# A change to a kernel

A Trainium2 kernel in Tile. Each change is traced through the code before it is run; then its result is given, and at the end why.

## The inputs

From the reference program:

~~~python
D_MODEL = 1024
BATCH = 1
SEQ = 512
DEPTH = 2
ROPE_THETA = 10000.0
NORM_EPS = 1e-6
Q_BLOCK = 128
NEG_INF = -1e30
N_BRANCHES = 3
DIFF_HEADS = 4
DIFF_HEAD_DIM = 64
DIFF_V_DIM = 2 * DIFF_HEAD_DIM
DIFF_WIDTH = DIFF_HEADS * DIFF_V_DIM
DIL_PATTERNS = ((128, 1), (512, 4), (2048, 16))
DIL_HEADS = 4
DIL_HEAD_DIM = 64
DIL_WIDTH = DIL_HEADS * DIL_HEAD_DIM
MLA_HEADS = 8
MLA_NOPE_DIM = 64
MLA_ROPE_DIM = 32
MLA_V_DIM = 64
MLA_Q_LORA = 768
MLA_KV_LORA = 256
MLA_WIDTH = MLA_HEADS * MLA_V_DIM
MLP_HIDDEN = 4 * D_MODEL
IN_COLS = (2 * DIFF_HEADS * 2 * DIFF_HEAD_DIM + DIFF_WIDTH
           + len(DIL_PATTERNS) * 3 * DIL_HEADS * DIL_HEAD_DIM
           + MLA_Q_LORA + MLA_KV_LORA + MLA_ROPE_DIM
           + N_BRANCHES * D_MODEL)
kernel_name = "hybrid_gated_diff_dilated_mla_encoder"
_drawn_inputs = setup_inputs
def setup_inputs(seed: int = 0) -> dict:
    key = jax.random.key(seed)
    ks = jax.random.split(key, 20)
    def nrm(k, shape, fan_in):
        return jax.random.normal(k, shape, jnp.float32) * (fan_in ** -0.5)
    def gain(k, shape):
        return 1.0 + 0.05 * jax.random.normal(k, shape, jnp.float32)
    return {
        "x": jax.random.normal(ks[0], (BATCH, SEQ, D_MODEL), jnp.float32),
        "w_in": nrm(ks[1], (DEPTH, D_MODEL, IN_COLS), D_MODEL),
        "b_gate": 0.01 * jax.random.normal(ks[2], (DEPTH, N_BRANCHES, D_MODEL), jnp.float32),
        "g_mix": gain(ks[3], (DEPTH, D_MODEL)),
        "diff_lambda": 0.1 * jax.random.normal(ks[4], (DEPTH, 4, DIFF_HEAD_DIM), jnp.float32),
        "g_diff": gain(ks[5], (DEPTH, DIFF_V_DIM)),
        "g_cq": gain(ks[6], (DEPTH, MLA_Q_LORA)),
        "g_ckv": gain(ks[7], (DEPTH, MLA_KV_LORA)),
        "w_uq": nrm(ks[8], (DEPTH, MLA_Q_LORA, MLA_HEADS * (MLA_NOPE_DIM + MLA_ROPE_DIM)), MLA_Q_LORA),
        "w_ukv": nrm(ks[9], (DEPTH, MLA_KV_LORA, MLA_HEADS * (MLA_NOPE_DIM + MLA_V_DIM)), MLA_KV_LORA),
        "w_o_diff": nrm(ks[10], (DEPTH, DIFF_WIDTH, D_MODEL), DIFF_WIDTH),
        "w_o_dil": nrm(ks[11], (DEPTH, DIL_WIDTH, D_MODEL), DIL_WIDTH),
        "w_o_mla": nrm(ks[12], (DEPTH, MLA_WIDTH, D_MODEL), MLA_WIDTH),
        "w_out": nrm(ks[13], (DEPTH, D_MODEL, D_MODEL), D_MODEL),
        "g_mlp": gain(ks[14], (DEPTH, D_MODEL)),
        "w_up": nrm(ks[15], (DEPTH, D_MODEL, MLP_HIDDEN), D_MODEL),
        "w_down": nrm(ks[16], (DEPTH, MLP_HIDDEN, D_MODEL), MLP_HIDDEN),
        "g_final": gain(ks[17], (D_MODEL,)),
    }
def setup_inputs(seed=0):
    import zlib
    import numpy as np
    out = dict(_drawn_inputs(seed))
    spreads = {}
    factors = {'b_gate': 8.0, 'g_cq': 8.0, 'g_ckv': 8.0}
    for name, (base, spread) in spreads.items():
        noise = np.random.default_rng([zlib.crc32(name.encode()), seed]).standard_normal(out[name].shape)
        drawn = base * np.exp(spread * noise) if base else spread * noise
        out[name] = jnp.asarray(drawn.astype(out[name].dtype))
    for name, factor in factors.items():
        out[name] = (out[name] * factor).astype(out[name].dtype)
    return out
~~~

## The kernel

This version passes the check below.

~~~python
import math
from contextlib import ExitStack
import concourse.bass as bass
import concourse.tile as tile
from concourse import mybir
from concourse._compat import with_exitstack
from concourse.masks import make_identity
F32 = mybir.dt.float32
F32R = mybir.dt.float32r
I32 = mybir.dt.int32
AF = mybir.ActivationFunctionType
OP = mybir.AluOpType
AX = mybir.AxisListType
PSUM = bass.MemoryType.PSUM
DRAM = bass.MemoryType.DRAM
S = 512
DM = 1024
KD = DM // 128
NL = 2
EPS = 1e-6
NEG = -1e30
LAY = {}
_o = 0
for _n, _w in ([("dq", 512), ("dk", 512), ("dv", 512)]
               + [(f"{t}{g}", 256) for g in range(3) for t in "qkv"]
               + [("cq", 768), ("ckv", 256), ("kr", 32)]
               + [(f"gate{i}", 1024) for i in range(3)]):
    LAY[_n] = _o
    _o += _w
IN_COLS = _o
def MARK(nc):
    def f(label):
        i = nc.cur_bb.bb.instructions
        MARKS.append((i[-1].name if len(i) else "", label))
    return f
MARKS = []
SEQS = ("mq0 mq1 mq2 dv0 mq3 du0 g20 g21 g22 g23",
        "du1 g24 y20 g25 y21 dv1 y22 g26 du2 y23 g27 y24 du3 y25 y26 y27 bv0 bv1 bs0 bo00 g00 g01",
        "bo01 g02 g03 y00 bv2 bs1 y01 g04 y02 bo10 g05 y03 g06 y04 bo11 g07 y05 y06 y07 g10 g11 g12 g13",
        "g14 y10 g15 y11 g16 y12 g17 y13 y14 y15 y16 y17")
@with_exitstack
def trunk(ctx, tc, x, w_in, b_gate, g_mix, diff_lambda, g_diff, g_cq, g_ckv, w_uq, w_ukv,
          w_o_diff, w_o_dil, w_o_mla, w_out, g_mlp, w_up, w_down, g_final,
          c_rope, c_mrope, c_mask0, c_mask12, out, stop=None, dbg=None):
    nc = tc.nc
    ten, act, dve = nc.tensor, nc.scalar, nc.vector
    if not tc.info.flags.auto_bufs:
        ctx.enter_context(tc.manual_schedule())
    BB = {} if tc.info.flags.auto_bufs else dict(bufs=1)
    cst = ctx.enter_context(tc.tile_pool(name="cst", bufs=1))
    sb = ctx.enter_context(tc.tile_pool(name="sb", **BB))
    ps = ctx.enter_context(tc.tile_pool(name="ps", **BB, space=PSUM))
    dr = ctx.enter_context(tc.tile_pool(name="dr", bufs=1, space=DRAM))
    BUFS = dict(co=8, qk=6, om=4, rx=2, t=5, v=4, pt=3, p=4, raw=2, wh=2, wl=2)
    cnt = [0]
    FIX = dict(t=6,pt=3,qk=8)
    mark = MARK(nc)
    AB = tc.info.flags.auto_bufs
    def T(tag, shape=None, dt=F32):
        cnt[0] += 1
        if shape is None:
            shape = dict(t=[128, S], th=[128, S], o=[128, S], p=[128, S], pd=[128, 1024], raw=[128, 2048]).get(tag, [128, 2, S])
        return sb.tile(shape, dt, name=f"{tag}_{cnt[0]}", tag=tag, **({} if AB and tag not in FIX else dict(bufs=FIX[tag])))
    def H(tag):
        return T(tag, [128, 2, S], F32R)
    def small(n, dt=F32):
        cnt[0] += 1
        return sb.tile([128, n], dt, name=f"sm_{cnt[0]}", tag=f"sm{n}", **({} if AB else dict(bufs=4)))
    def P(tag, shape=(128, S)):
        cnt[0] += 1
        return ps.tile(list(shape), F32, name=f"ps_{tag}{cnt[0]}", tag=tag,
                       bufs=dict(mm=4, s=2, tp=1, av=1)[tag])
    def dma(dst, src):
        return nc.sync.dma_start(dst, src)
    def copy(dst, src, scale=1.0):
        return act.activation(dst, src, AF.Copy, scale=scale)
    big = cst.tile([128, 2824], F32, name="big")
    CR = big[:, 0:1024].rearrange("p (a n) -> p a n", a=2)
    R = big[:, 1024:1536]
    mask0 = big[:, 1536:2432]
    mask12 = big[:, 2432:2688].rearrange("p (g k) -> p g k", g=2)
    ident = big[:, 2688:2816]
    ones = big[:, 2816:2817]
    make_identity(nc, ident)
    dve.memset(ones, 1.0)
    dma(mask0, c_mask0)
    dma(mask12, c_mask12.rearrange("p (g k) -> p g k", g=2))
    def load(src, shape):
        n = 1
        for d in shape:
            n *= d
        r = T("raw")
        v = r[:, :n]
        if len(shape) == 2:
            v = v.rearrange("p (k n) -> p k n", n=shape[1])
        elif len(shape) == 3:
            v = v.rearrange("p (k a n) -> p k a n", a=shape[1], n=shape[2])
        nc.gpsimd.dma_start(v, src)
        return v
    def wview(w, k0, kc, c0, n):
        return w[k0 * 128:(k0 + kc) * 128, c0:c0 + n].rearrange("(k p) n -> p k n", p=128)
    def split(src, kc, n, pieces=None):
        wh = T("wh", [128, 1024], F32R)
        wl = T("wl", [128, 1024], F32R)
        if pieces is None:
            pieces = [(src, lambda w: w[:, :kc * n].rearrange("p (k n) -> p k n", n=n))]
        for s_, f in pieces:
            copy(f(wh), s_)
            dve.tensor_sub(f(wl), s_, f(wh))
        v = [w[:, :kc * n].rearrange("p (k n) -> p k n", n=n) for w in (wh, wl)]
        return v[0], v[1]
    def mm3(o, wh, wl, acts, c0=0, m=128, first=True, last=True, kw=0):
        n = len(acts)
        for k in range(n):
            lh = wh[:, kw + k, c0:c0 + m]
            ll = wl[:, kw + k, c0:c0 + m]
            ten.matmul(o, lh, acts[k][:, 0], start=first and k == 0, stop=False)
            ten.matmul(o, lh, acts[k][:, 1], start=False, stop=False)
            ten.matmul(o, ll, acts[k][:, 0], start=False, stop=last and k == n - 1)
    def hilo(dst, src):
        copy(dst[:, 0], src)
        dve.tensor_sub(dst[:, 1], src, dst[:, 0])
    def rsqrt(v, n):
        y = small(n, I32)
        dve.tensor_scalar(y, v.bitcast(I32), 1, None, op0=OP.arith_shift_right)
        f = small(n)
        dve.tensor_scalar(f.bitcast(I32), y, -1, 0x5f3759df, op0=OP.mult, op1=OP.add)
        for _ in range(3):
            t = small(n)
            dve.tensor_mul(t, f, f)
            dve.tensor_mul(t, t, v)
            dve.tensor_scalar(t, t, -0.5, 1.5, op0=OP.mult, op1=OP.add)
            g = small(n)
            dve.tensor_mul(g, f, t)
            f = g
        return f
    def token_sums(acc):
        p = P("tp")
        for j in range(4):
            ten.matmul(p[:, j:j + 1], acc[:, 128 * j:128 * j + 128], ones, start=True, stop=True)
        return p[:, 0:4]
    def spread(st):
        p = P("tp")
        for j in range(4):
            ten.transpose(p[:, 128 * j:128 * j + 128], st[:, j:j + 1].to_broadcast([128, 128]), ident)
        return p
    dcnt = [0]
    def dump(ap):
        if dbg is not None:
            dma(dbg[dcnt[0]], ap)
            dcnt[0] += 1
    xs = dr.tile([128, KD, S], F32, name="xs")
    hall = cst.tile([128, KD, 2, S], F32R, name="hall")
    h = [hall[:, k] for k in range(KD)]
    class Norm:
        def __init__(self, gvec):
            self.g = gvec
            self.acc = None
        def chunk(self, k, xk):
            self.split(k, xk)
            self.sq(xk)
        def split(self, k, xk):
            g = self.g[:, k:k + 1]
            copy(h[k][:, 0], xk, scale=g)
            dve.scalar_tensor_tensor(h[k][:, 1], xk, g, h[k][:, 0], OP.mult, OP.subtract)
        def sq(self, xk):
            if self.acc is None:
                self.acc = sb.tile([128, S], F32, name=f"acc{cnt[0]}", tag="acc", bufs=1)
                act.activation(self.acc, xk, AF.Square)
            else:
                t = T("t")
                act.activation(t, xk, AF.Square)
                dve.tensor_add(self.acc, self.acc, t)
        def stat(self, d, tag):
            p = token_sums(self.acc)
            v = small(4)
            dve.tensor_scalar(v, p, 1.0 / d, EPS, op0=OP.mult, op1=OP.add)
            y = rsqrt(v, 4)
            o = sb.tile([128, 4], F32, name=f"{tag}{cnt[0]}", tag=tag, bufs=2)
            dve.tensor_copy(o, y)
            return o
    def vec(src, n, tag):
        cnt[0] += 1
        t = sb.tile([128, n], F32, name=f"{tag}{cnt[0]}", tag=tag, bufs=2)
        dma(t, src.rearrange("(k p) -> p k", p=128))
        return t
    xr = x[0].rearrange("(p r) d -> r p d", r=4)
    xin = [T("v", [128, 2, S]) for _ in range(4)]
    for a in range(2):
        for r in range(4):
            dma(xin[r][:, a], xr[r][:, S * a:S * a + S])
    norm = Norm(vec(g_mix[0], KD, "gv"))
    xt = []
    for k in range(KD):
        p = P("mm")
        for r in range(4):
            ten.transpose(p[:, 128 * r:128 * r + 128], xin[r][:, k // 4, 128 * (k % 4):128 * (k % 4) + 128], ident)
        if k % 2 == 0:
            xp = T("co", [128, 2, S])
        xt.append(xp[:, k % 2])
        copy(xt[k], p)
        norm.split(k, xt[k])
    for k in range(KD):
        dma(xs[:, k], xt[k])
        norm.sq(xt[k])
    def layer(l, norm):
        mark("start")
        lam_init = 0.8 - 0.6 * math.exp(-0.3 * l)
        W = w_in[l]
        gcq = vec(g_cq[l], 6, "gcq")
        gckv = vec(g_ckv[l], 2, "gckv")
        gd = vec(g_diff[l], 1, "gd")
        dve.tensor_scalar(gd, gd, 1.0 - lam_init, None, op0=OP.mult)
        gmlp = vec(g_mlp[l], KD, "gv")
        bg = sb.tile([128, 3, KD], F32, name=f"bg{l}", tag="bg", bufs=2)
        dma(bg, b_gate[l].rearrange("i (k p) -> p i k", p=128))
        dve.tensor_scalar(bg, bg, 0.5, None, op0=OP.mult)
        dl = T("t")
        dma(dl[:, :256], bass.AP(tensor=diff_lambda.tensor, offset=diff_lambda.offset + l * 256,
                                 ap=[[0, 128], [1, 256]]))
        l2 = small(2)
        for i in range(2):
            dve.tensor_tensor_reduce(dl[:, 256 + 64 * i:320 + 64 * i], dl[:, 128 * i:128 * i + 64],
                                     dl[:, 128 * i + 64:128 * i + 128], 1.0, 0.0, OP.mult, OP.add,
                                     accum_out=l2[:, i:i + 1])
        le = small(2)
        act.activation(le, l2, AF.Exp)
        nlam = sb.tile([128, 1], F32, name=f"nlam{l}", tag="nlam", bufs=2)
        dve.tensor_sub(nlam, le[:, 1:2], le[:, 0:1])
        dve.tensor_scalar(nlam, nlam, -lam_init, None, op0=OP.add)
        Rt = norm.stat(DM, "Rt")
        rp = spread(Rt)
        dma(CR, c_rope.rearrange("p (a n) -> p a n", a=2))
        copy(R, rp)
        for a in range(2):
            dve.tensor_mul(CR[:, a], CR[:, a], rp)
        mark("lat")
        def latent(name, n, g):
            nk = n // 128
            raws = []
            nm = Norm(None)
            for c in range(0, n, 256):
                rw = load(wview(W, 0, 8, LAY[name] + c, 256), [8, 256])
                ct = T("qk", [128, 2, S])
                for i in range(2):
                    wh, wl = split(rw[:, :, 128 * i:128 * i + 128], 8, 128)
                    p = P("mm")
                    mm3(p, wh, wl, h)
                    copy(ct[:, i], p)
                    nm.sq(p)
                    raws.append(ct[:, i])
            pt = token_sums(nm.acc)
            r2 = small(4)
            dve.tensor_mul(r2, Rt, Rt)
            v = small(4)
            dve.tensor_mul(v, pt, r2)
            dve.tensor_scalar(v, v, 1.0 / n, EPS, op0=OP.mult, op1=OP.add)
            y = rsqrt(v, 4)
            f = small(4)
            dve.tensor_mul(f, y, Rt)
            fp = spread(f)
            res = []
            for k in range(nk):
                t = T("t")
                dve.scalar_tensor_tensor(t, raws[k], g[:, k:k + 1], fp, OP.mult, OP.mult)
                c = H("co")
                hilo(c, t)
                res.append(c)
            return res
        mark("ckv")
        ckv = latent("ckv", 256, gckv)
        mark("kr")
        mro = [T("t"), T("t")]
        for a in range(2):
            dma(mro[a], c_mrope[:, a * S:(a + 1) * S])
        rw = load(wview(W, 0, 8, LAY["kr"], 32), [8, 32])
        wh = T("wh", [128, 1024], F32R)
        wl = T("wl", [128, 1024], F32R)
        whv, wlv = (w[:, :512].rearrange("p (k n) -> p k n", n=64) for w in (wh, wl))
        for a in range(2):
            z = whv[:, :, 32 * a:32 * a + 32]
            dve.memset(whv[:, :, 32 * a + 16:32 * a + 32].bitcast(F32), 0.0)
            dve.memset(wlv[:, :, 32 * a + 16:32 * a + 32].bitcast(F32), 0.0)
            copy(whv[:, :, 32 * a:32 * a + 16], rw[:, :, 16 * a:16 * a + 16])
            dve.tensor_sub(wlv[:, :, 32 * a:32 * a + 16], rw[:, :, 16 * a:16 * a + 16],
                           whv[:, :, 32 * a:32 * a + 16])
        p = P("mm")
        mm3(p[:64], whv, wlv, h, m=64)
        for a in range(2):
            dve.tensor_mul(mro[a][:64], mro[a][:64], R[:64])
        t1, t2 = T("t"), T("t")
        dve.tensor_mul(t1[:64], p[:64], mro[0][:64])
        dve.tensor_mul(t2[0:32], p[32:64], mro[1][32:64])
        dve.tensor_mul(t2[32:64], p[0:32], mro[1][0:32])
        dve.tensor_sub(t1[0:32], t1[0:32], t2[0:32])
        dve.tensor_add(t1[32:64], t1[32:64], t2[32:64])
        kr = H("rx")
        copy(kr[:64, 0], t1[:64])
        dve.tensor_sub(kr[:64, 1], t1[:64], kr[:64, 0])
        krd = dr.tile([32, 2, S], F32, name=f"krd{l}")
        dma(krd[0:16], kr.bitcast(F32)[0:16])
        dma(krd[16:32], kr.bitcast(F32)[32:48])
        mark("cq")
        cq = latent("cq", 768, gcq)
        mark("KV")
        rw = load(wview(w_ukv[l], 0, 2, 0, 1024), [2, 8, 128])
        pk = [(rw[:, :, :, 0:64], lambda w: w.rearrange("p (k h d) -> p k h d", h=8, d=64))]
        khw, klw = split(None, 2, 512, pk)
        knope = []
        kdr = dr.tile([8, 64, 2, S], F32, name=f"kdr{l}")
        for pr in range(4):
            p = P("mm")
            mm3(p, khw, klw, ckv, c0=128 * pr)
            t = H("rx")
            copy(t[:, 0], p)
            dve.tensor_sub(t[:, 1], p, t[:, 0])
            dma(kdr[2 * pr:2 * pr + 2], t.bitcast(F32))
        pv = [(rw[:, :, :, 64:128], lambda w: w.rearrange("p (k h d) -> p k h d", h=8, d=64))]
        vhw, vlw = split(None, 2, 512, pv)
        V = [H("v").rearrange("p a (b c) -> p (a b) c", c=256) for _ in range(4)]
        def vwrite(dst, src, scale=None):
            for hd in range(2):
                hi, lo = (0, 64) if hd == 0 else (192, 128)
                s_ = src[:, 64 * hd:64 * hd + 64]
                if scale is None:
                    copy(dst[:, hi:hi + 64], s_)
                    dve.tensor_sub(dst[:, lo:lo + 64], s_, dst[:, hi:hi + 64])
                else:
                    copy(dst[:, hi:hi + 64], s_, scale=scale)
                    dve.scalar_tensor_tensor(dst[:, lo:lo + 64], s_, scale, dst[:, hi:hi + 64],
                                             OP.mult, OP.subtract)
        def vproj(o, wh, wl, acts, b, n, first=True, last=True):
            for k in range(len(acts)):
                a0 = acts[k][:, 0, 128 * b:128 * b + 128]
                a1 = acts[k][:, 1, 128 * b:128 * b + 128]
                st = first and k == 0
                en = last and k == len(acts) - 1
                ten.matmul(o, a0, wh[:, k, :n], start=st, stop=False)
                ten.matmul(o, a0, wl[:, k, :n], start=False, stop=False)
                ten.matmul(o, a1, wh[:, k, :n], start=False, stop=en)
        for b in range(4):
            p = P("mm")
            vproj(p, vhw, vlw, ckv, b, 512)
            for pr in range(4):
                vwrite(V[pr][:, b], p[:, 128 * pr:128 * pr + 128])
        mark("rq")
        mrq = [T("t"), T("t")]
        for a in range(2):
            dma(mrq[a], c_mrope[:, a * S:(a + 1) * S])
        wq4 = w_uq[l].rearrange("(k p) (h d) -> p k h d", p=128, d=96)
        rw = T("raw")[:, :1536].rearrange("p (k h d) -> p k h d", h=8, d=32)
        for k in range(6):
            dma(rw[:, k], wq4[:, k, :, 64:96])
        xp = []
        for a in range(2):
            pc = [(rw[:, :, :, 16 * a:16 * a + 16],
                   lambda w: w[:, :768].rearrange("p (k h d) -> p k h d", h=8, d=16))]
            wh, wl = split(None, 6, 128, pc)
            p = P("mm")
            mm3(p, wh, wl, cq)
            xp.append(p)
        def rope(x1, x2, c, s):
            ta, tb = T("t"), T("t")
            dve.tensor_mul(ta, x1, c)
            dve.tensor_mul(tb, x2, s)
            dve.tensor_sub(ta, ta, tb)
            r1 = H("rx")
            hilo(r1, ta)
            ta, tb = T("t"), T("t")
            dve.tensor_mul(ta, x2, c)
            dve.tensor_mul(tb, x1, s)
            dve.tensor_add(ta, ta, tb)
            r2 = H("rx")
            hilo(r2, ta)
            return r1, r2
        r1, r2 = rope(xp[0], xp[1], mrq[0], mrq[1])
        rqd = dr.tile([8, 2, 16, 2, S], F32, name=f"rqd{l}")
        dma(rqd[:, 0], r1.bitcast(F32))
        dma(rqd[:, 1], r2.bitcast(F32))
        def mla_q(pr):
            rw = load(None, [6, 128]) if False else None
            rw = T("raw")[:, :768].rearrange("p (k h d) -> p k h d", h=2, d=64)
            for i in range(2):
                dma(rw[:, :, i], wq4[:, :, 2 * pr + i, 0:64])
            wh, wl = split(rw.rearrange("p k h d -> p k (h d)"), 6, 128)
            p = P("mm")
            mm3(p, wh, wl, cq)
            t = H("rx")
            copy(t[:, 0], p)
            dve.tensor_sub(t[:, 1], p, t[:, 0])
            heads = []
            for i in range(2):
                hd = 2 * pr + i
                qq, kk = H("qk"), H("qk")
                dma(qq.bitcast(F32)[0:64], t.bitcast(F32)[64 * i:64 * i + 64])
                dma(qq.bitcast(F32)[64:96], rqd[hd].rearrange("a d b n -> (a d) b n"))
                dma(kk.bitcast(F32)[0:64], kdr[hd])
                dma(kk.bitcast(F32)[64:96], krd)
                heads.append((qq, kk))
            return heads
        def transposed(blocks):
            p = P("tp")
            for i, s_ in enumerate(blocks):
                ten.transpose(p[:, 128 * i:128 * i + 128], s_, ident)
            t = H("pt")
            copy(t[:, 0], p)
            dve.tensor_sub(t[:, 1], p, t[:, 0])
            return t
        def av_head(av, i, O):
            t = T("t")
            r, o = (slice(0, 64), slice(64, 128)) if i == 0 else (slice(64, 128), slice(0, 64))
            copy(t[r], av[o])
            dve.tensor_add(t[r], t[r], av[r])
            copy(O[r, 0], t[r])
            dve.tensor_sub(O[r, 1], t[r], O[r, 0])
        def softmax_block(sp, n, scale, tgt):
            m = small(1)
            dve.reduce_max(m, sp, axis=AX.X)
            dve.tensor_scalar(m, m, -scale, None, op0=OP.mult)
            lsum = small(1)
            act.activation(tgt, sp, AF.Exp, bias=m, scale=scale, accum_out=lsum)
            return lsum
        def av_dense(av, V, vs, pb, hf, last=True):
            for kp in range(2):
                t = transposed([pb[j][:, 128 * (2 * kp + kj):128 * (2 * kp + kj) + 128]
                                for kj in range(2) for j in range(2)])
                for kj in range(2):
                    for u in range(2):
                        ten.matmul(av[:, 256 * hf:256 * hf + 256], V[:, 2 * kp + kj, vs],
                                   t[:, u, 256 * kj:256 * kj + 256],
                                   start=kp == 0 and kj == 0 and u == 0,
                                   stop=last and kp == 1 and kj == 1 and u == 1)
        def mla_half(pr, i, heads, O, hf, st):
            sc = 96 ** -0.5
            qq, kk = heads[i]
            if hf == 0:
                st["av"] = P("av")
            av = st["av"]
            pb = []
            for b in (2 * hf, 2 * hf + 1):
                sp = P("s")
                q0 = qq[:96, 0, 128 * b:128 * b + 128]
                q1 = qq[:96, 1, 128 * b:128 * b + 128]
                ten.matmul(sp, q0, kk[:96, 0], start=True, stop=False)
                ten.matmul(sp, q0, kk[:96, 1], start=False, stop=False)
                ten.matmul(sp, q1, kk[:96, 0], start=False, stop=True)
                pp = T("p")
                ls = softmax_block(sp, S, sc, pp)
                rl = small(1)
                dve.reciprocal(rl, ls)
                dve.tensor_scalar(pp, pp, rl, None, op0=OP.mult)
                pb.append(pp)
            av_dense(av, V[pr], slice(128 * i, 128 * i + 128), pb, hf)
            if hf == 1:
                av_head(av, i, O)
        def qk_unit(cols):
            rw = T("raw").rearrange("p (k c d) -> p k c d", c=4, d=64)
            if cols[1] == cols[0] + 64 and cols[3] == cols[2] + 64:
                for i in range(2):
                    dma(rw[:, :, 2 * i:2 * i + 2].rearrange("p k c d -> p k (c d)"),
                        wview(W, 0, 8, cols[2 * i], 128))
            else:
                for i in range(4):
                    dma(rw[:, :, i], wview(W, 0, 8, cols[i], 64))
            xp = []
            for a in range(2):
                pc = [(rw[:, :, :, 32 * a:32 * a + 32].rearrange("p k c d -> p (k c) d"),
                       lambda w: w.rearrange("p (k d) -> p k d", d=32))]
                wh, wl = split(None, 8, 128, pc)
                p = P("mm")
                mm3(p, wh, wl, h)
                xp.append(p)
            rr = rope(xp[0], xp[1], CR[:, 0], CR[:, 1])
            q2 = H("qk")
            kks = []
            for i in range(2):
                kk = H("qk")
                for a in range(2):
                    src = rr[a].bitcast(F32)
                    for u in range(2):
                        dma(q2.bitcast(F32)[64 * u + 32 * a:64 * u + 32 * a + 32, i],
                            src[32 * i:32 * i + 32, u])
                        dma(kk.bitcast(F32)[64 * u + 32 * a:64 * u + 32 * a + 32],
                            src[64 + 32 * i:96 + 32 * i])
                kks.append(kk)
            return q2, kks
        def diff_v(hp):
            rw = load(wview(W, 0, 8, LAY["dv"] + 256 * hp, 256), [8, 256])
            VH, VL = (H("v").rearrange("p a (b c) -> p (a b) c", c=256) for _ in range(2))
            ws = [split(rw[:, 4 * i:4 * i + 4], 4, 256) for i in range(2)]
            for b in range(4):
                p = P("mm")
                for i in range(2):
                    vproj(p[:, :256], ws[i][0], ws[i][1], h[4 * i:4 * i + 4], b, 256,
                          first=i == 0, last=i == 1)
                copy(VH[:, b], p[:, :256], scale=Rt[:, b:b + 1])
                dve.scalar_tensor_tensor(VL[:, b], p[:, :256], Rt[:, b:b + 1], VH[:, b],
                                         OP.mult, OP.subtract)
            return VH, VL
        def diff_half(hd, unit, Vh, Vl, O, hf, st):
            q2, kks = unit
            sc = 64 ** -0.5
            if hf == 0:
                st["o"] = T("o")
                st["s"] = sb.tile([128, 4], F32, name=f"sinv{cnt[0]}", tag="sinv", bufs=2)
            o, sinv = st["o"], st["s"]
            vc = 128 * (hd % 2)
            if True:
                av = P("av", [128, 2, 256])
                pb = []
                for b in (2 * hf, 2 * hf + 1):
                    pp, ls = [], []
                    for i in range(2):
                        sp = P("s")
                        qb = q2[:, i, 128 * b:128 * b + 128]
                        ten.matmul(sp, qb, kks[i][:, 0], start=True, stop=False)
                        ten.matmul(sp, qb, kks[i][:, 1], start=False, stop=True)
                        t = T("p")
                        ls.append(softmax_block(sp, S, sc, t))
                        pp.append(t)
                    dve.reciprocal(sinv[:, b:b + 1], ls[0])
                    c = small(1)
                    dve.reciprocal(c, ls[1])
                    dve.tensor_mul(c, c, ls[0])
                    dve.tensor_mul(c, c, nlam)
                    dve.scalar_tensor_tensor(pp[0], pp[1], c, pp[0], OP.mult, OP.add)
                    pb.append(pp[0])
                for kp in range(2):
                    t = transposed([pb[j][:, 128 * (2 * kp + kj):128 * (2 * kp + kj) + 128]
                                    for kj in range(2) for j in range(2)])
                    for kj in range(2):
                        kc = 2 * kp + kj
                        a0 = t[:, 0, 256 * kj:256 * kj + 256]
                        a1 = t[:, 1, 256 * kj:256 * kj + 256]
                        ten.matmul(av[:, 0], Vh[:, kc, vc:vc + 128], a0, start=kc == 0, stop=False)
                        ten.matmul(av[:, 0], Vh[:, kc, vc:vc + 128], a1, start=False, stop=False)
                        ten.matmul(av[:, 0], Vl[:, kc, vc:vc + 128], a0, start=False, stop=kc == 3)
                copy(o[:, 256 * hf:256 * hf + 256], av[:, 0])
            if hf == 0:
                return
            sq = T("t")
            act.activation(sq, o, AF.Square)
            pt = token_sums(sq)
            s2 = small(4)
            dve.tensor_mul(s2, sinv, sinv)
            v = small(4)
            dve.tensor_mul(v, pt, s2)
            dve.tensor_scalar(v, v, 1.0 / 128, EPS, op0=OP.mult, op1=OP.add)
            y = rsqrt(v, 4)
            f = small(4)
            dve.tensor_mul(f, y, sinv)
            fp = spread(f)
            dve.scalar_tensor_tensor(sq, o, gd, fp, OP.mult, OP.mult)
            hilo(O, sq)
        def dil_v(parts, VT):
            rw = T("raw").rearrange("p (k c) -> p k c", c=256)
            for i, (g, pr) in enumerate(parts):
                dma(rw[:, :, 128 * i:128 * i + 128], wview(W, 0, 8, LAY[f"v{g}"] + 128 * pr, 128))
            ws = [split(rw[:, 4 * i:4 * i + 4], 4, 256) for i in range(2)]
            for q in parts:
                VT[q] = H("v").rearrange("p a (b c) -> p (a b) c", c=256)
            for b in range(4):
                p = P("mm")
                for i in range(2):
                    vproj(p[:, :256], ws[i][0], ws[i][1], h[4 * i:4 * i + 4], b, 256,
                          first=i == 0, last=i == 1)
                for i, q in enumerate(parts):
                    vwrite(VT[q][:, b], p[:, 128 * i:128 * i + 128], scale=Rt[:, b:b + 1])
        def dil_half(hs, VT, pr, i, O, hf, st):
            sc = 64 ** -0.5
            vs = slice(128 * i, 128 * i + 128)
            av = P("av", [128, 2, 2, 128])
            if True:
                pb = []
                for b in (2 * hf, 2 * hf + 1):
                    bs = slice(128 * b, 128 * b + 128)
                    s0 = P("s")
                    q, kk = hs[0]
                    ten.matmul(s0, q[:, bs], kk[:, 0], start=True, stop=False)
                    ten.matmul(s0, q[:, bs], kk[:, 1], start=False, stop=True)
                    s1 = P("s", [128, 2, 2, 128])
                    for g in (1, 2):
                        q, kk = hs[g]
                        ten.matmul(s1[:, g - 1], q[:, bs], kk[:, :, bs], start=True, stop=True)
                    pd = T("pd")
                    pp = pd[:, :768]
                    m = small(2)
                    dve.tensor_tensor_reduce(pp[:, :S], s0, mask0[:, 128 * (3 - b):128 * (3 - b) + S],
                                             1.0, -3e38, OP.add, OP.max, accum_out=m[:, 0:1])
                    t = pd[:, 768:].rearrange("p (g k) -> p g k", g=2)
                    dve.tensor_add(t, s1[:, :, 1], mask12)
                    dve.tensor_tensor_reduce(pp[:, S:].rearrange("p (g k) -> p g k", g=2), s1[:, :, 0], t,
                                             1.0, -3e38, OP.add, OP.max, accum_out=m[:, 1:2])
                    mm = small(1)
                    dve.tensor_max(mm, m[:, 0:1], m[:, 1:2])
                    dve.tensor_scalar(mm, mm, -sc, None, op0=OP.mult)
                    ls = small(1)
                    act.activation(pp, pp, AF.Exp, bias=mm, scale=sc, accum_out=ls)
                    rl = small(1)
                    dve.reciprocal(rl, ls)
                    dve.tensor_scalar(pp, pp, rl, None, op0=OP.mult)
                    pb.append(pp)
                t = transposed([pb[j][:, S + 128 * g:S + 128 * g + 128] for g in range(2) for j in range(2)])
                for g in range(2):
                    for j in range(2):
                        c = 256 * g + 128 * j
                        ten.matmul(av[:, j], VT[1 + g, pr][:, 2 * hf + j, vs], t[:, :, c:c + 128],
                                   start=g == 0 and j == 0, stop=False)
                for kp in range(2):
                    t = transposed([pb[j][:, 128 * (2 * kp + kj):128 * (2 * kp + kj) + 128]
                                    for kj in range(2) for j in range(2)])
                    for kj in range(2):
                        for u in range(2):
                            ten.matmul(av[:, :, 0], VT[0, pr][:, 2 * kp + kj, vs], t[:, u, 256 * kj:256 * kj + 256],
                                       start=False, stop=kp == 1 and kj == 1 and u == 1)
            t = T("t")[:, :256].rearrange("p (j q) -> p j q", j=2)
            r, o = (slice(0, 64), slice(64, 128)) if i == 0 else (slice(64, 128), slice(0, 64))
            copy(t[r], av[o, :, 0])
            dve.tensor_add(t[r], t[r], av[r, :, 0])
            dve.tensor_add(t[r], t[r], av[r, :, 1])
            qs = slice(256 * hf, 256 * hf + 256)
            hi, lo = (O[r, u, qs].rearrange("p (j q) -> p j q", j=2) for u in range(2))
            copy(hi, t[r])
            dve.tensor_sub(lo, t[r], hi)
        th, accs, merged, held = {}, {}, {}, {}
        def gate(br, m):
            if m % 2 == 0:
                held["g"] = load(wview(W, 0, 8, LAY[f"gate{br}"] + 128 * m, 256), [8, 256])
            wh, wl = split(held["g"][:, :, 128 * (m % 2):128 * (m % 2) + 128], 8, 128)
            pg = P("mm")
            mm3(pg, wh, wl, h)
            t = T("th")
            dve.tensor_mul(t, pg, R)
            act.activation(t, t, AF.Tanh, bias=bg[:, br, m:m + 1], scale=0.5)
            th[br, m] = t
        def ymerge(br, wo, Os, m):
            Os = [Os[k] for k in sorted(Os)]
            kc = len(Os)
            n = min(1024 // kc, 512)
            if 128 * m % n == 0:
                held["y"] = split(load(wview(wo[l], 0, kc, 128 * m, n), [kc, n]), kc, n)
            py = P("mm")
            mm3(py, *held["y"], Os, c0=128 * m % n)
            t = th.pop((br, m))
            if br == 2:
                if m % 2 == 0:
                    held["a"] = T("co")
                accs[m] = held["a"][:, m % 2]
                dve.scalar_tensor_tensor(accs[m], t, 1.0, py, OP.add, OP.mult)
            else:
                dve.scalar_tensor_tensor(t, t, 1.0, py, OP.add, OP.mult)
                dve.tensor_add(accs[m], accs[m], t)
            if br == 1:
                mg = H("qk" if m < 6 else "om")
                copy(mg[:, 0], accs[m], scale=0.5)
                dve.scalar_tensor_tensor(mg[:, 1], accs[m], 0.5, mg[:, 0], OP.mult, OP.subtract)
                merged[m] = mg
        A = []
        hq, O_mla, O_diff, O_dil, DV, DU, VT, hs = {}, {}, {}, {}, {}, {}, {}, {}
        def a_item(cost, needs, fn):
            A.append((cost, needs, fn))
        def put(d, k, fn):
            def go():
                d[k] = fn()
            return go
        def mla_step(pr, i, hf, st):
            def go():
                if pr not in O_mla:
                    O_mla[pr] = H("om")
                mla_half(pr, i, hq[pr], O_mla[pr], hf, st)
            return go
        def diff_step(hd, hf, st):
            def go():
                if hf == 0:
                    O_diff[hd] = H("co")
                diff_half(hd, DU[hd], *DV[hd // 2], O_diff[hd], hf, st)
            return go
        def dil_step(pr, i, hf, st):
            def go():
                if pr not in O_dil:
                    O_dil[pr] = H("om")
                dil_half(hs[pr, i], VT, pr, i, O_dil[pr], hf, st)
            return go
        def diff_unit(hd):
            c = 128 * hd
            return qk_unit([LAY["dq"] + c, LAY["dq"] + c + 64, LAY["dk"] + c, LAY["dk"] + c + 64])
        def dil_own(pr, i):
            def go():
                c = 128 * pr + 64 * i
                q2, kks = qk_unit([LAY["q0"] + c, LAY["q1"] + c, LAY["k0"] + c, LAY["k1"] + c])
                for g in range(2):
                    hs.setdefault((pr, i), [None] * 3)[g] = (q2[:, g], kks[g])
            return go
        def dil_shared(pr):
            def go():
                c = 128 * pr
                q2, kks = qk_unit([LAY["q2"] + c, LAY["q2"] + c + 64, LAY["k2"] + c, LAY["k2"] + c + 64])
                for i in range(2):
                    hs.setdefault((pr, i), [None] * 3)[2] = (q2[:, i], kks[i])
            return go
        a = a_item
        def bind(f, *x):
            return lambda: f(*x)
        for pr in range(4):
            for i in range(2):
                st = {}
                for hf in range(2):
                    a(1.0, [f"mq{pr}"], mla_step(pr, i, hf, st))
        for hd in range(4):
            st = {}
            for hf in range(2):
                a(2.2, [f"dv{hd // 2}", f"du{hd}"], diff_step(hd, hf, st))
        for pr in range(2):
            for i in range(2):
                st = {}
                for hf in range(2):
                    a(2.2, ["bv1" if pr == 0 else "bv2", f"bs{pr}", f"bo{pr}{i}"], dil_step(pr, i, hf, st))
        g = {br: [(f"g{br}{m}", 1.0, bind(gate, br, m)) for m in range(8)] for br in range(3)}
        y = {br: [(f"y{br}{m}", c, bind(ymerge, br, wo, Os, m)) for m in range(8)]
             for br, wo, Os, c in ((0, w_o_diff, O_diff, .5), (2, w_o_mla, O_mla, .5), (1, w_o_dil, O_dil, .25))}
        dv = [(f"dv{p}", 2.0, put(DV, p, bind(diff_v, p))) for p in range(2)]
        du = [(f"du{p}", 2.0, put(DU, p, bind(diff_unit, p))) for p in range(4)]
        mq = [(f"mq{p}", 1.0, put(hq, p, bind(mla_q, p))) for p in range(4)]
        bv = [("bv0", 2.0, bind(dil_v, [(0, 0), (1, 0)], VT)), ("bv1", 2.0, bind(dil_v, [(2, 0), (2, 1)], VT)),
              ("bv2", 2.0, bind(dil_v, [(0, 1), (1, 1)], VT))]
        bs = [(f"bs{p}", 2.0, dil_shared(p)) for p in range(2)]
        bo = {(p, i): (f"bo{p}{i}", 2.0, dil_own(p, i)) for p in range(2) for i in range(2)}
        item = {it[0]: it for br in range(3) for it in g[br] + y[br]}
        for it in dv + du + mq + bv + bs + list(bo.values()):
            item[it[0]] = it
        seqs = [[item[n] for n in q.split()] for q in SEQS]
        def run(items, feed):
            ta, tb = sum(x[0] for x in items), sum(x[1] for x in feed)
            ca = cb = 0.0
            feed = list(feed)
            while items or feed:
                if items and (not feed or cb * ta >= tb * ca):
                    cost, needs, fn = items.pop(0)
                    while not set(needs) <= emitted:
                        n, c, f = feed.pop(0)
                        mark(n)
                        f()
                        cb += c
                        emitted.add(n)
                    mark("A")
                    fn()
                    ca += cost
                else:
                    n, c, f = feed.pop(0)
                    mark(n)
                    f()
                    cb += c
                    emitted.add(n)
        emitted = set()
        run(A[:16], seqs[0])
        run(A[16:24], seqs[1])
        run(A[24:], seqs[2])
        run([], seqs[3])
        merged = [merged[m] for m in range(KD)]
        for o in merged:
            dump(o.bitcast(F32))
        mark("wout")
        xt = []
        for i in range(4):
            t = T("co", [128, 2, S])
            d = dma(t, xs[:, 2 * i:2 * i + 2])
            xt += [t[:, 0], t[:, 1]]
        n2 = Norm(gmlp)
        for mp in range(4):
            rw = load(wview(w_out[l], 0, 8, 256 * mp, 256), [8, 256])
            for i in range(2):
                m = 2 * mp + i
                wh, wl = split(rw[:, :, 128 * i:128 * i + 128], 8, 128)
                p = P("mm")
                mm3(p, wh, wl, merged)
                dve.tensor_add(xt[m], xt[m], p)
                n2.chunk(m, xt[m])
        for i in range(4):
            dump(xt[2 * i])
        mark("mlp")
        last = l == NL - 1
        nn = Norm(vec(g_final if last else g_mix[l + 1], KD, "gv"))
        R2 = None
        for hf in range(2):
            us = []
            for jp in range(8):
                rw = load(wview(w_up[l], 0, 8, 2048 * hf + 256 * jp, 256), [8, 256])
                for i in range(2):
                    wh, wl = split(rw[:, :, 128 * i:128 * i + 128], 8, 128)
                    p = P("mm")
                    mm3(p, wh, wl, h)
                    t = T("t")
                    act.activation(t, p, AF.Relu)
                    dve.scalar_tensor_tensor(t, p, 0.0, t, OP.max, OP.mult)
                    n = len(us)
                    u = H("co" if n < 4 else "qk" if n < 10 else "om" if n < 14 else "v")
                    hilo(u, t)
                    us.append(u)
                if hf == 0 and jp == 0:
                    Rt2 = n2.stat(DM, "Rt")
                    sq = small(4)
                    dve.tensor_mul(sq, Rt2, Rt2)
                    R2 = R
                    copy(R2, spread(sq))
            for mp in range(4):
                ws = []
                pp = [P("mm"), P("mm")]
                for q in range(2):
                    rw = load(wview(w_down[l], 16 * hf + 8 * q, 8, 256 * mp, 256), [8, 256])
                    for i in range(2):
                        wh, wl = split(rw[:, :, 128 * i:128 * i + 128], 8, 128)
                        mm3(pp[i], wh, wl, us[8 * q:8 * q + 8], first=q == 0, last=q == 1)
                for i in range(2):
                    m = 2 * mp + i
                    t = T("t")
                    dve.tensor_mul(t, pp[i], R2)
                    dve.tensor_add(xt[m], xt[m], t)
                    if hf == 1:
                        if last:
                            nn.sq(xt[m])
                        else:
                            dma(xs[:, m], xt[m])
                            nn.chunk(m, xt[m])
        return nn, xt
    for l in range(NL):
        norm, xt = layer(l, norm)
    Rt = norm.stat(DM, "Rt")
    for k in range(KD):
        copy(xt[k], xt[k], scale=norm.g[:, k:k + 1])
    orow = out[0].rearrange("(p r) d -> r p d", r=4)
    for r in range(4):
        ot = T("v", [128, 2, S])
        for q in range(2):
            p = P("mm")
            for k in range(4):
                ten.transpose(p[:, 128 * k:128 * k + 128], xt[4 * q + k][:, 128 * r:128 * r + 128], ident)
            if q == 0:
                copy(ot[:, q], p, scale=Rt[:, r:r + 1])
            else:
                dve.tensor_scalar(ot[:, q], p, Rt[:, r:r + 1], None, op0=OP.mult)
            dma(orow[r][:, S * q:S * q + S], ot[:, q])
_INS = ["x", "w_in", "b_gate", "g_mix", "diff_lambda", "g_diff", "g_cq", "g_ckv", "w_uq", "w_ukv",
        "w_o_diff", "w_o_dil", "w_o_mla", "w_out", "g_mlp", "w_up", "w_down", "g_final"]
_OUTS = [((1, 512, 1024), "float32")]
def _constants():
    import numpy as np
    j = np.arange(S)
    t = 4 * (j % 128) + j // 128
    def table(half, rep):
        inv = np.float32(10000.0) ** (-np.arange(half, dtype=np.float32) / np.float32(half))
        ang = t.astype(np.float32)[None, :] * inv.astype(np.float32)[:, None]
        cs = np.concatenate([np.cos(ang.astype(np.float64)), np.sin(ang.astype(np.float64))], axis=1)
        return np.tile(cs.astype(np.float32), (rep, 1))
    p = np.arange(128)
    m0 = np.concatenate([np.where(np.abs(4 * (p[:, None] - p[None, :]) + 3 - s) <= 64, 0.0, NEG)
                         for s in range(7)], axis=1).astype(np.float32)
    m1 = np.where(np.abs(p[:, None] - p[None, :]) <= 64, 0.0, NEG)
    m2 = np.where(p[:, None] % 4 == p[None, :] % 4, 0.0, NEG)
    return dict(c_rope=table(32, 4), c_mrope=table(16, 8), c_mask0=m0,
                c_mask12=np.concatenate([m1, m2], axis=1).astype(np.float32))
def kernel(**inputs):
    import numpy as _np
    import concourse.bacc as _bacc
    import concourse.tile as _tile
    from concourse import mybir as _mybir
    from concourse.bass_utils import run_bass_kernel_spmd as _run
    nc = _bacc.Bacc("TRN2", target_bir_lowering=False, num_devices=1)
    arrays, args = {}, []
    given = {n: _np.ascontiguousarray(inputs[n]) for n in _INS}
    given.update(_constants())
    for name, a in given.items():
        arrays[f"in_{name}_dram"] = a
        args.append(nc.dram_tensor(f"in_{name}_dram", a.shape, _mybir.dt.from_np(a.dtype), kind="ExternalInput").ap())
    for i, (shape, dtype) in enumerate(_OUTS):
        dt = _mybir.dt.from_np(_np.dtype(dtype))
        args.append(nc.dram_tensor(f"out_{i}_dram", shape, dt, kind="ExternalOutput").ap())
    with _tile.TileContext(nc, auto_bufs=True) as tc:
        trunk(tc, *args)
    r = _run(nc, [arrays], core_ids=[0])
    got = tuple(r.results[0][f"out_{i}_dram"] for i in range(len(_OUTS)))
    return got[0]
~~~

## The check

Each version is built for the chip and then run in the instruction-level simulator with its race detector on. The run must end, and the outputs must be finite and agree with the reference within bounds. A version can fail by a data race, a semaphore race, a deadlock, NaN or inf, wrong values, a read of memory that it has not written, or a refusal by the build. The simulator fills memory that was never written with NaN and refuses most reads of bytes that still belong to an earlier tile. Tile gives a tile its slot at its first write; tiles of one tag take their slots in the order in which the code first writes them, while other ready work may be reordered; a deadlock over slots is found when the kernel is built.

## Change 1, to the kernel above

~~~diff
--- before.py
+++ after.py
@@ -83,8 +83,6 @@
     ones = big[:, 2816:2817]
     make_identity(nc, ident)
     dve.memset(ones, 1.0)
-    dma(mask0, c_mask0)
-    dma(mask12, c_mask12.rearrange("p (g k) -> p g k", g=2))
     def load(src, shape):
         n = 1
         for d in shape:
@@ -303,6 +301,9 @@
         mark("cq")
         cq = latent("cq", 768, gcq)
         mark("KV")
+        if l == 0:
+            dma(mask0, c_mask0)
+            dma(mask12, c_mask12.rearrange("p (g k) -> p g k", g=2))
         rw = load(wview(w_ukv[l], 0, 2, 0, 1024), [2, 8, 128])
         pk = [(rw[:, :, :, 0:64], lambda w: w.rearrange("p (k h d) -> p k h d", h=8, d=64))]
         khw, klw = split(None, 2, 512, pk)
~~~

### Trace

1. The diff has two hunks.
   - Hunk 1 removes two loads at the head of `trunk`: `dma(mask0, c_mask0)` and `dma(mask12, c_mask12.rearrange(...))`. They write `big[:, 1536:2432]` and `big[:, 2432:2688]`, in the `cst` tile `big`, bufs=1.
   - Hunk 2 puts the same two calls inside `layer`, after `mark("KV")` and before the `w_ukv` load, under `if l == 0:`. No tag, shape, PSUM bank or hand-written semaphore changes.

2. Names in the new place. `layer` is nested in `trunk`, so `mask0`, `mask12`, `c_mask0`, `c_mask12` and `dma` are closure names. If `layer` assigned any of them, Python would make that name local and the new line would fail. Its assignments include `rw`, `khw`, `V`, `mro`, `mrq`, `xt`, `merged`, `g`, `y`, `dv`, `item`; none is a mask name or `dma`. `mm` is assigned only in `dil_half`, whose scope is separate. The names resolve to the outer views.

3. Shapes and bounds. `mask0` spans 2432-1536 = 896 columns; `m0` concatenates 7 blocks of 128 = 896. `mask12` spans 256 columns, viewed as [128, 2, 128]; `c_mask12` is two 128-column blocks, rearranged alike. Both sides are float32 and the DMA is issued from `nc.sync`, HBM to SBUF. The operands are legal and unchanged.

4. Does any read of the masks come before the new writes? The readers are in `dil_half`: `mask0[:, 128 * (3 - b):128 * (3 - b) + S]` and `dve.tensor_add(t, s1[:, :, 1], mask12)`. For b=0 the slice is 384:896, for b=1 256:768, for b=3 0:512; all lie within 896. `dil_half` runs only through `dil_step`, which sits in A[24:] (16 MLA steps, 8 diff steps, then 8 dilated ones). `run(A[24:], seqs[2])` is emitted well after `mark("KV")` in the same layer. For l=0 the writes are traced first, so each reader has a read-after-write dependency on the DMA.

5. Does layer 1 still hold valid masks? With l=1 the guard skips the loads, and `dil_half` reads again. Other writers of `big` are `make_identity(nc, ident)` on 2688:2816, the memset of `ones` on 2816:2817, `dma(CR, ...)` and `dve.tensor_mul(CR[:, a], CR[:, a], rp)` on 0:1024, `copy(R, rp)` and `copy(R2, ...)` on 1024:1536. None touches 1536:2688. `big` has one allocation in a bufs=1 pool and is never reallocated, so the layer-0 bytes survive.

6. First write and the slot of `big`. Tile gives the slot at the first write. `make_identity(nc, ident)` still writes `big` first, then `ones`. The removed DMAs came after both, so the slot is taken at the same point.

7. Could the moved DMA conflict with accesses to the same tile that are now near it? By then `big` has readers in flight: `ident` in transposes inside `spread`, `ones` in `token_sums`, `R` in `mro` multiplies, `CR` later in `qk_unit`. Their columns are disjoint from 1536:2688. If dependencies were tracked coarsely over the whole tile, the DMA would merely wait for earlier accessors, and later readers would wait for it. Earlier accessors never depend on the masks, so even the coarse case has no cycle.

8. Does the new position on the sync queue produce a deadlock? The DMAs sit after those of `latent` "cq" and the `krd` stores, and before the `kdr` stores. They need no new slot, and their only possible predecessors are earlier instructions. The following `load` is issued by `nc.gpsimd`, a different queue. A data dependency of the mask DMA can only be on something emitted before it, so the program order stays a valid order. Slot order within each tag is also unchanged, since neither call takes a tile. No wait is formed toward a later instruction.

9. Completion. The Trainium skill's DMA page says that landing is guaranteed only by the full semaphore count, not by queue order. Here Tile generates that wait from the recorded write and the VectorE reads, in either position. With `auto_bufs=True`, scheduling may move ready work, yet a recorded read-after-write edge holds. Nothing in `dil_half` reads masks through a separate untracked handle; both views are slices of `big`.

10. Numerics: the values loaded are the same constants, so mask sums, maxima and exponents are the same.

11. Weighing. The riskiest new access is the first `mask0[:, 384:896]` read in layer 0's first dilated half; it is closed by `dma(mask0, c_mask0)` being emitted at "KV" ahead of `run(A[24:], seqs[2])`. The layer-1 read is closed by no writer touching 1536:2688. The forecast is that the check is passed.

Verdict before the run: it passes the check (chance of passing: 96 in 100).

### Result

The version passed the check.

## Why change 1 passed

A near version read memory that it had not written, or went out of bounds:

~~~text
RuntimeError: Attempt to read data for sbuf tensor big_66 (id: 6) accessed memory that's uninitialized
~~~

From that version to this one:

~~~diff
--- before.py
+++ after.py
@@ -302,4 +302,7 @@
         cq = latent("cq", 768, gcq)
         mark("KV")
+        if l == 0:
+            dma(mask0, c_mask0)
+            dma(mask12, c_mask12.rearrange("p (g k) -> p g k", g=2))
         rw = load(wview(w_ukv[l], 0, 2, 0, 1024), [2, 8, 128])
         pk = [(rw[:, :, :, 0:64], lambda w: w.rearrange("p (k h d) -> p k h d", h=8, d=64))]
~~~

The easy way to break this move is to leave a reader of the mask columns without a writer. `dil_half` is the only reader, through `mask0[:, 128 * (3 - b):128 * (3 - b) + S]` and `mask12`. It is reached only from `run(A[24:], seqs[2])`, which comes after `mark("KV")` in the same layer.

`dma(mask0, c_mask0)` and the `mask12` load therefore precede every reader in code order. By the language's account Tile tracks the read-after-write and makes the semaphores.

In layer 1 the guard `if l == 0:` skips the loads. The bytes survive because `big` is a single `cst` tile, and its other writers stay in columns 0:1536 (`CR`, `R`, `R2`) and 2688:2817 (`ident`, `ones`).

The near version has none of the three added lines, so nothing writes columns 1536:2688. Its message names an uninitialized read of `big_66` but not the instruction. The reader is likely the first `tensor_tensor_reduce` on `mask0`, since `dil_half` writes it before the `mask12` add and both go to `dve`. The deciding rule, that a read of unwritten memory fails, comes from the check and the message.

On a chip. No chip run of this version is shown, and a pass in the simulator leaves that open.

The trace in hindsight. The forecast was right. Steps 4 and 5 decided it: the readers lie in A[24:], after the load, and nothing overwrites 1536:2688 before layer 1.

Step 8 is false where it says that on the sync queue the loads sit "after those of `latent` "cq"". `latent` issues its loads by `load`, which calls `nc.gpsimd.dma_start`, so it puts no DMA on the sync queue. The last sync transfers written before the masks in layer 0 are the two `krd` stores. The deadlock argument does not need the false words.

The counts hold: 16 + 8 + 8 items, 896 and 256 columns, slices 384:896 to 0:512. The result settles the doubt about a cycle at build time in this version.

To carry over. When a constant's load moves into a loop under a first-trip guard, check that every reader is emitted after it in that trip, and that no other writer of the shared tile touches those columns on later trips.
